# A change to a kernel

A Trainium2 kernel in raw Bass. Each change is traced through the code before it is run; then its result is given, and at the end why.

## The inputs

From the reference program:

~~~python
D_MODEL = 1024
BATCH = 1
SEQ = 1024
DEPTH = 1
PLE_DIM = 256
MIX_WIDTH = D_MODEL
HG_WIDTH = D_MODEL // 2
HG_HEADS = 4
HG_DK = HG_WIDTH // HG_HEADS
HG_DV = HG_WIDTH // HG_HEADS
HG_CHUNK = 64
SB_WIDTH = MIX_WIDTH - HG_WIDTH
SB_HEADS = 8
SB_DH = SB_WIDTH // SB_HEADS
SB_BLOCK = 128
D_FF = -(-8 * D_MODEL // (3 * 256)) * 256
IN_COLS = 4 * HG_WIDTH + 3 * SB_WIDTH
EPS = 1e-6
CHUNK = 64
Q_BLOCK = 128
NEG_INF = -1e30
MLA_HEADS = 8
MLA_Q_RANK = 256
MLA_KV_RANK = 128
MLA_NOPE = 64
MLA_ROPE = 32
MLA_QK = MLA_NOPE + MLA_ROPE
MLA_V = 64
ROPE_THETA = 10000.0
DIFF_HEADS = 4
DIFF_QK = 64
DIFF_V = 2 * DIFF_QK
MIX_WIDTH_2 = MLA_HEADS * MLA_V + DIFF_HEADS * DIFF_V
NUM_BUCKETS = 32
MAX_DISTANCE = 1024
D_FF_2 = 2816
CONV_WIDTH = 3
OFF_Q_LAT = 0
OFF_KV_LAT = OFF_Q_LAT + MLA_Q_RANK
OFF_K_ROPE = OFF_KV_LAT + MLA_KV_RANK
OFF_DIFF_Q = OFF_K_ROPE + MLA_ROPE
OFF_DIFF_K = OFF_DIFF_Q + DIFF_HEADS * 2 * DIFF_QK
OFF_DIFF_V = OFF_DIFF_K + DIFF_HEADS * 2 * DIFF_QK
def setup_inputs(seed=0):
    out = dict(first_inputs(seed))
    for name, value in second_inputs(seed + 1).items():
        if name != "x":
            out[name + "_2"] = value
    return out
def setup_inputs(seed=0):
    import zlib
    import numpy as np
    out = dict(_drawn_inputs(seed))
    spreads = {}
    factors = {'q_lat_norm_g_2': 8.0,
     'kv_lat_norm_g_2': 7.899,
     'mla_q_norm_g_2': 8.0,
     'mla_k_norm_g_2': 8.0,
     'lambda_q2_2': 8.0,
     'lambda_k2_2': 8.0,
     'conv_b_2': 26.901,
     'ple_norm_g_2': 31.027,
     'diff_q_norm_g_2': 6.134,
     'diff_k_norm_g_2': 5.247,
     'lambda_q1_2': 5.697,
     'lambda_k1_2': 3.512,
     'diff_out_norm_g_2': 5.261,
     'ffn_norm_g_2': 3.408}
    for name, (base, spread) in spreads.items():
        noise = np.random.default_rng([zlib.crc32(name.encode()), seed]).standard_normal(out[name].shape)
        drawn = base * np.exp(spread * noise) if base else spread * noise
        out[name] = jnp.asarray(drawn.astype(out[name].dtype))
    for name, factor in factors.items():
        out[name] = (out[name] * factor).astype(out[name].dtype)
    return out
~~~

## The kernel

This version passes the check below. Parts that the changes do not touch are left out, as marked.

~~~python
import math
from contextlib import ExitStack, contextmanager
import numpy as np
import concourse.bass as bass
from concourse import mybir
F32 = mybir.dt.float32
F32R = mybir.dt.float32r
U8 = mybir.dt.uint8
ACT = mybir.ActivationFunctionType
ALU = mybir.AluOpType
AX = mybir.AxisListType
P = 128
T = 1024
D = 1024
KT = D // P
TT = T // P
HALF = 512
# ... lines 18 to 20 left out
SB_DH = 64
PAIRS = 512 // (2 * SB_DH)
FF_TILES = 2816 // P
MLA_H, MLA_NOPE, MLA_ROPE = 8, 64, 32
MLA_QK = MLA_NOPE + MLA_ROPE
DIFF_H = 4
# ... lines 27 to 30 left out
LEVELS = [64, 32, 16, 8, 4, 2, 1]
class Count:
    def __init__(self, prog, name, by=1):
        self.sem = prog.ctx.enter_context(prog.nc.semaphore(name))
        self.name, self.by, self.const, self.rate, self.reg = name, by, 0, 0, None
        prog.counts[name] = self
    def inc(self, ins):
        ins.then_inc(self.sem, self.by)
        self.const += self.by
        return self.now()
    def now(self):
        return (self, self.const, self.rate, self.reg)
# ... lines 43 to 45 left out
        self.count = Count(prog, "done_" + name)
# ... lines 47 to 72 left out
    def did(self, ins):
        return self.count.inc(ins)
class Prog:
    def __init__(self, nc, ctx, rates):
        self.nc, self.ctx, self.counts, self.rates = nc, ctx, {}, rates
# ... lines 78 to 82 left out
        self.sp = Engine(self, nc.sync, "sp")
        self.engines = [self.pe, self.act, self.dve, self.pool, self.sp]
        self.compute = [self.pe, self.act, self.dve, self.pool]
    def meet(self, extra=()):
        t = [e.count.now() for e in self.compute] + [c.now() for c in extra]
        for e in self.engines:
            e.need(*t)
    @contextmanager
    def loop(self, n):
        key = self.loops
        self.loops += 1
        rate = self.rates.get(key, {})
        start = {k: c.const for k, c in self.counts.items()}
        with self.nc.Fori(0, n, 1) as i:
            for e in self.engines:
                e.seen = {}
            for k, c in self.counts.items():
                c.rate, c.reg = rate.get(k, 0), i
                if c.rate and c.const == 0:
                    pass
            yield i
        for e in self.engines:
            e.seen = {}
        got = {k: c.const - start.get(k, 0) for k, c in self.counts.items()}
        if key in self.rates:
            assert {k: v for k, v in got.items() if v} == {k: v for k, v in rate.items() if v}
        self.rates[key] = got
        for k, c in self.counts.items():
            c.const = start.get(k, 0) + n * got[k]
            c.rate, c.reg = 0, None
class Stream:
    def __init__(self, pr, dram, sb):
        self.pr, self.dram = pr, dram
        self.raw = [sb(f"w_raw{s}", [P, UNIT], F32) for s in range(RING)]
        self.hi = [sb(f"w_hi{s}", [P, UNIT], F32R) for s in range(RING)]
        self.lo = [sb(f"w_lo{s}", [P, UNIT], F32R) for s in range(RING)]
# ... lines 119 to 125 left out
        pr = self.pr
# ... lines 127 to 129 left out
        pr = self.pr
        pr.act.need(self.loaded[s].now(), self.used[s].now())
        hi = self.hi_done[s].inc(pr.act.e.activation(self.hi[s][:], self.raw[s][:], ACT.Copy))
# ... lines 133 to 147 left out
class Kernel:
# ... lines 149 to 153 left out
    def sb(self, ctx, name, shape, dt=F32):
        return ctx.enter_context(self.nc.sbuf_tensor(name, shape, dt))
    def dma(self, dst, src):
        self.n_dma += 1
        c = Count(self.pr, f"dma_{self.n_dma}", 16)
        return c.inc(self.pr.sp.e.dma_start(dst, src))
# ... lines 160 to 168 left out
    def split_to(self, hi, lo, src, after=(), src_ps=None):
        pr = self.pr
        pr.act.need(*after)
        h = pr.act.did(pr.act.e.activation(hi, src, ACT.Copy))
        pr.dve.need(*after, h)
        return h, pr.dve.did(pr.dve.e.tensor_tensor(lo, src, hi.bitcast(F32), ALU.subtract))
# ... lines 175 to 180 left out
    def token_rstd(self, r, sums, dim, after):
        pr = self.pr
        pr.act.need(*after)
        t = pr.act.did(pr.act.e.activation(r, sums, ACT.Sqrt, scale=1.0 / dim, bias=self.eps[:, 0:1]))
        pr.dve.need(t)
        return pr.dve.did(pr.dve.e.reciprocal(r, r))
    def spread_rows(self, r, r_done, diag, out):
        pr = self.pr
# ... lines 189 to 200 left out
    def prepare(self, src, gain, UH, UL, sq=None, after=()):
        pr = self.pr
# ... lines 203 to 235 left out
    def pair(self, p):
        return self.PS[:, 2 * p:2 * p + 2, :].rearrange("p a b -> p (a b)")
# ... lines 238 to 242 left out
    def product(self, index, UH, UL, kt=KT, width=P):
        pr, st = self.pr, self.st
        s = st.take(index)
        p, last = self.channels(s, UH, UL, range(kt), lambda k: slice(k * P, k * P + width), width)
        return p, st.give(s, last), s
    def channels(self, s, UH, UL, ks, cols, width=P):
# ... lines 249 to 258 left out
        pr, st = self.pr, self.st
# ... lines 260 to 282 left out
        pr, st = self.pr, self.st
# ... lines 284 to 307 left out
        nc, pr, a = self.nc, self.pr, self.a
        self.n_dma = 0
        self.turn = 0
        sb = lambda n, s, dt=F32: self.sb(ctx, n, s, dt)
        self.PS = ctx.enter_context(nc.psum_tensor("PS", [P, 8, HALF], F32))
        self.free = [Count(pr, f"psum_free{p}") for p in range(4)]
        self.st = Stream(pr, a["weights"], sb)
        self.H = sb("H", [P, KT, T])
# ... lines 316 to 322 left out
        self.ident = sb("ident", [P, P])
# ... lines 324 to 327 left out
        ready = [pr.dve.did(nc.vector.memset(self.ones[:], 1.0)),
                 pr.pool.did(nc.gpsimd.memset(first[:, 0:1], 0.0)),
                 pr.dve.did(nc.vector.memset(self.eps[:], EPS))]
# ... lines 331 to 337 left out
    def g(self, name):
        at, n = self.at[name]
        return self.gains[:, at:at + n]
# ... lines 341 to 351 left out
        return [self.sb(ctx, f"u_{x}_{tag}", [P, KT, T], F32R) for x in ("hi", "lo")]
    def normed_input(self, gain, UH, UL, scratch, rows, after=None):
        pr = self.pr
# ... lines 355 to 358 left out
    def first_mixer(self, ctx):
        pr, H = self.pr, self.H
        big = self.sb(ctx, "mixer1", [P, 12, T])
        rows = self.sb(ctx, "mixer1_rows", [P, T])
        with ExitStack() as c:
            UH, UL = self.operand(c, "1")
# ... lines 365 to 378 left out
    def hgrn(self, ctx, big):
        pr, H, PS = self.pr, self.H, self.PS
# ... lines 381 to 385 left out
        scores = self.sb(ctx, "hg_scores", [P, TT, P])
# ... lines 387 to 412 left out
        with pr.loop(HGH) as j:
# ... lines 414 to 508 left out
            for c in range(1, TT):
                if c > 1:
                    dve.need(st)
                    st = dve.did(dve.e.scalar_tensor_tensor(
# ... lines 513 to 515 left out
                mm = pe.e.matmul(self.pair(2)[:, chunks[c]], x_t[0][:, chunks[c]], kk[:, chunks[c - 1]],
# ... lines 517 to 521 left out
        for t, tk in enumerate(chunks):
            tile = e_t[t % 2][:, 0:HALF].rearrange("p (k c) -> p k c", c=P)
            act.need(act.count.now())
            s = act.did(act.e.activation(tile, H[:, 0:4, tk], ACT.Square, accum_out=self.sums[:, t:t + 1]))
        s = self.token_rstd(self.rt2[:], self.sums[:], HG, (s,))
        used = [None, None]
        for k in range(HGH):
            act.need(used[k % 2])
            gate = act.did(act.e.activation(x_t[k % 2], big[:, k, :], ACT.Silu))
            dve.need(gate, s)
            for t, tk in enumerate(chunks):
# ... lines 533 to 543 stand in the diff
                z = scores(n, items[n])
            n = step - 2
            if 0 <= n < N:
                pe.need(ready[n], copied.get(n - 1))
                for b in range(blocks(items[n])):
                    cols = slice(b * P, (b + 1) * P)
                    mm = pe.e.transpose(self.pair(2)[:, cols], a_buf[n % na][:, cols], self.ident[:])
# ... lines 551 to 559 stand in the diff
                av[n] = pe.did(mm)
            n = step - 1
            if 0 <= n < N:
                ready[n] = after(n, items[n], mid[n])
            n = step - 2
            if 0 <= n < N:
                cols = slice(0, blocks(items[n]) * P)
                e = copier(n) if copier else act
                e.need(turned[n], av.get(n - nt))
                if e is act:
                    i = e.e.activation(at_buf[n % nt][:, cols], self.pair(2)[:, cols], ACT.Copy)
                else:
                    i = e.e.tensor_copy(at_buf[n % nt][:, cols], self.pair(2)[:, cols])
                copied[n] = e.did(i)
            n = step
            if n < N:
                mid[n] = before(n, items[n], z, turned.get(n - na))
# ... lines 577 to 582 stand in the diff
    def score(self, pair, cols, qh, ql, kh, kl):
        for ps, c0, n in self.banks_of(pair, cols):
            mm = self.mm3([ps], qh, ql, [kh[:, c0:c0 + n]], [kl[:, c0:c0 + n]], True, True)
        return self.pr.pe.did(mm)
    def stick_breaking(self, ctx, big):
# ... lines 588 to 594 stand in the diff
        at_buf = [sb(f"sb_at{i}", [P, T]) for i in range(2)]
        strict, loose = sb("sb_strict", [P, P]), sb("sb_loose", [P, P])
# ... lines 597 to 616 stand in the diff
                act.need(z, scanned.get(n - 2), free)
                o = act.did(act.e.activation(om[w][:, 0:cols], ps, ACT.Sigmoid, scale=-scale))
                b = read[n] = act.did(act.e.activation(bt[:, 0:cols], ps, ACT.Sigmoid, scale=scale))
                pool.need(o, weighed.get(n - 2))
                o = pool.did(pool.e.tensor_tensor(om[w][:, diag], om[w][:, diag], strict[:], ALU.mult))
                pool.need(b, o)
                pool.did(pool.e.tensor_tensor(om[w][:, diag], om[w][:, diag], loose[:], ALU.add))
# ... lines 624 to 630 stand in the diff
                r = scanned[n] = dve.did(dve.e.tensor_tensor_scan(
                    back(rem[w]), back(om[w]), back(om[w]), 1.0, ALU.mult, ALU.bypass))
                e = pool if n % 3 == 0 else dve
                e.need(r, masked)
                weighed[n] = e.did(e.e.tensor_tensor(
# ... lines 636 to 647 stand in the diff
        with ExitStack() as c:
            Y = self.sb(c, "mix1", [P, KT, T])
            UH, UL = self.operand(c, "o1")
            rows, s0, s1 = (self.sb(c, f"o1_t{k}", [P, T]) for k in range(3))
            for t in range(TT):
                tk = slice(t * P, (t + 1) * P)
                act.need(act.count.now())
                s = act.did(act.e.activation(s0[:, 0:HALF].rearrange("p (k c) -> p k c", c=P), H[:, 4:8, tk],
                                             ACT.Square, accum_out=self.sums[:, t:t + 1]))
            r = self.token_rstd(self.rt[:], self.sums[:], HG, (s,))
            dve.need(r)
            scaled = []
            for k in range(4, 8):
                for t in range(TT):
                    tk = slice(t * P, (t + 1) * P)
# ... lines 663 to 675 left out
        pr = self.pr
        act, dve, pe = pr.act, pr.dve, pr.pe
        for k, src in enumerate(slots):
# ... lines 679 to 686 left out
    def scaled_parts(self, hi, lo, src, gain, after, free=None):
        pr = self.pr
        act, dve = pr.act, pr.dve
        act.need(after)
        h = act.did(act.e.activation(hi, src, ACT.Copy, scale=gain))
        dve.need(h, after)
        i = dve.e.scalar_tensor_tensor(lo, src, gain, hi.bitcast(F32), ALU.mult, ALU.subtract)
        return [h, free.inc(i) if free else dve.did(i)]
    def add_normed(self, Y, gain, rows, s0, s1):
        pr, H = self.pr, self.H
        act, dve, pool, pe = pr.act, pr.dve, pr.pool, pr.pe
        sq, used = [s0[:], s1[:]], [None, None]
# ... lines 699 to 718 left out
    def feed_forward(self, conv):
        pr, H, st, PS = self.pr, self.H, self.st, self.PS
        act, dve, pool, pe = pr.act, pr.dve, pr.pool, pr.pe
        tag = "f2" if conv else "f1"
        with ExitStack() as c:
            UH, UL = self.operand(c, tag)
# ... lines 725 to 806 left out
    def ple(self, p_dram, norm):
        pr, H, st = self.pr, self.H, self.st
        act, dve, pool, pe = pr.act, pr.dve, pr.pool, pr.pe
        tag = "p2" if norm else "p1"
        with ExitStack() as c:
            UH, UL = self.operand(c, tag)
            PP = self.sb(c, f"{tag}_pp", [P, KT, T])
# ... lines 814 to 838 left out
            def step(j, w, index):
# ... lines 840 to 852 left out
                done = dve.did(dve.e.tensor_tensor(H[:, j, :], H[:, j, :], t, ALU.add))
# ... lines 854 to 861 left out
            for j in range(2 * RING, KT):
                step(j, j % 2, g0 + j)
            pr.meet(self.free)
    def second_mixer(self):
        pr, H = self.pr, self.H
        with ExitStack() as c:
            res = self.sb(c, "mixer2", [P, 16, T])
# ... lines 869 to 895 stand in the diff
            dve.need(done)
            self.free[p].inc(dve.e.tensor_tensor(H[:, j, :], H[:, j, :], self.pair(p), ALU.add))
            st.split(s)
        with pr.loop(2) as i:
            self.turn = 0
            for j in range(RING):
                step(i * RING + j, i * RING + (g0 + j))
        st.g = g0 + 2 * RING
# ... lines 904 to 927 stand in the diff
        dve.did(dve.e.memset(self.gout8[:], 1.0))
        dve.need(dve.count.now())
        dve.did(dve.e.tensor_scalar(self.gout8[:, 0:DIFF_H], self.g("diff_out_norm_g_2").to_broadcast([P, DIFF_H]),
# ... lines 931 to 934 left out
        pe.need(dve.count.now())
        t = pe.did(pe.e.matmul(PS[:, 0, 0:2], self.ones[:], lam2[:], start=True, stop=True))
# ... lines 937 to 947 left out
        lines = self.nc.dram_tensor("bias_lines", (DIFF_H, P, BIAS_LEN), F32)
        pe.need(*ins)
        dve.need(*ins)
        wrote = []
        for h in range(DIFF_H):
            dve.need(pe.count.now())
            t = dve.did(dve.e.tensor_scalar(spread[:], self.ones[0:NBUCKET, :], table[:, h:h + 1], None, ALU.mult))
            pe.need(t, act.count.now())
            pe.e.matmul(PS[:, 2, :], spread[:], bucket0[:, 0:HALF], start=True, stop=True)
            pe.e.matmul(PS[:, 3, :], spread[:], bucket0[:, HALF:T], start=True, stop=True)
# ... lines 958 to 1001 stand in the diff
                    ps = self.pair(m)
                    dve.need(z[m], free, weights.get(n - 3))
# ... lines 1004 to 1010 stand in the diff
                    act.need(t2)
                    ls.append(act.did(act.e.activation(pb[:, 0:cols], pb[:, 0:cols], ACT.Exp,
# ... lines 1013 to 1019 stand in the diff
                t3 = dve.did(dve.e.reciprocal(small[:, s, 4:6], small[:, s, 2:4]))
                dve.need(t3)
                t4 = dve.did(dve.e.tensor_scalar(small[:, s, 6:7], small[:, s, 5:6], nlam[:], small[:, s, 2:3],
                                                 ALU.mult, ALU.mult))
                dve.need(t4)
# ... lines 1025 to 1048 stand in the diff
        sb = lambda n, s, dt=F32: self.sb(ctx, n, s, dt)
        W = TT * MLA_QK
# ... lines 1051 to 1057 stand in the diff
        rg = sb("mla_rope_gain", [P, 2, MLA_ROPE])
        ngain = sb("mla_nope_gain", [P, 2])
        small = sb("mla_small", [P, 4, 4])
        norms = sb("mla_norms", [P, 2, TT])
        rt = sb("mla_latent_r", [P, 2, TT])
        tmp = sb("mla_tmp", [P, 2, TT, MLA_ROPE])
        ins = [self.dma(rope[:].rearrange("p a b c -> p (a b c)"), self.a["rope"]),
               self.dma(rg[:].rearrange("p a b -> p (a b)"), self.a["rope_gain"].partition_broadcast(P))]
# ... lines 1066 to 1071 left out
        with ExitStack() as c:
            LH, LL = (self.sb(c, f"mla_l{x}", [P, 3, T], F32R) for x in "hl")
            sq = [res[:, 4, :], res[:, 5, :]]
            for n, (first, count, name) in enumerate(((0, 2, "q_lat_norm_g_2"), (2, 1, "kv_lat_norm_g_2"))):
                src = [res[:, 12 + first + k, :] for k in range(count)]
                s = self.prepare(src, self.g(name), LH[:, first:first + count, :], LL[:, first:first + count, :],
                                 sq=sq)
                self.token_rstd(rt[:, n, :], PS[:, 7, 0:TT], count * P, (s,))
                pr.meet(self.free)
            for t in range(TT):
                mm = pe.e.transpose(PS[:, 6, t * MLA_ROPE:(t + 1) * MLA_ROPE],
# ... lines 1083 to 1088 left out
            for t in range(TT):
                tk = slice(t * P, (t + 1) * P)
                p = self.claim()
                for b in range(2):
                    for k, s in enumerate((s0, s1)):
# ... lines 1094 to 1098 left out
                        if t == TT - 1 and b == 1:
                            done = st.give(s, mm)
                if t < TT - 1:
                    done = pe.did(mm)
# ... lines 1103 to 1111 left out
            for t in range(TT):
                tk = slice(t * P, (t + 1) * P)
                p = self.claim()
                for b in range(2):
                    cols, out = slice(b * 512, (b + 1) * 512), PS[:, 2 * p + b, :]
                    pe.e.matmul(out, LH[:, 2, tk], st.hi[s][:, cols], start=True, stop=False)
                    pe.e.matmul(out, LH[:, 2, tk], st.lo[s][:, cols], start=False, stop=False)
                    mm = pe.e.matmul(out, LL[:, 2, tk], st.hi[s][:, cols], start=False, stop=True)
                done = st.give(s, mm) if t == TT - 1 else pe.did(mm)
                act.need(done)
                act.did(act.e.activation(kt[:, :, t * MLA_NOPE:(t + 1) * MLA_NOPE],
                                         PS[:, 2 * p, :].rearrange("p (h c) -> p h c", c=MLA_NOPE),
                                         ACT.Copy, scale=rt[:, 1, t:t + 1]))
                self.free[p].inc(act.e.activation(V[:, :, tk], PS[:, 2 * p + 1, :].rearrange(
# ... lines 1126 to 1134 stand in the diff
            a, b = slice(0, HALF_R), slice(HALF_R, MLA_ROPE)
            cos, sin = rope[:, 0], rope[:, 1]
            e.need(e.count.now())
            t = e.did(e.e.tensor_tensor(x, x, gain.unsqueeze(1).to_broadcast([P, TT, MLA_ROPE]), ALU.mult))
            e.need(t)
            e.did(e.e.tensor_tensor(tmp[:, 0, :, a], x[:, :, b], sin, ALU.mult))
            e.did(e.e.tensor_tensor(tmp[:, 0, :, b], x[:, :, a], sin, ALU.mult))
            e.did(e.e.tensor_tensor(tmp[:, 1, :, a], x[:, :, a], cos, ALU.mult))
            t = e.did(e.e.tensor_tensor(tmp[:, 1, :, b], x[:, :, b], cos, ALU.mult))
            e.need(t)
            e.did(e.e.tensor_tensor(x[:, :, a], tmp[:, 1, :, a], tmp[:, 0, :, a], ALU.subtract))
            return e.did(e.e.tensor_tensor(x[:, :, b], tmp[:, 1, :, b], tmp[:, 0, :, b], ALU.add))
        t = act.did(act.e.activation(tmp[:, 0], kr[:], ACT.Square))
# ... lines 1148 to 1212 stand in the diff
BIAS_LEN = T + P - 1
def build_program(nc, rates, a, gains, out):
    k = Kernel.__new__(Kernel)
# ... lines 1216 to 1218 left out
def _lay(inp):
# ... lines 1220 to 1231 left out
    def rows(w, k):
        return [w[k * P:(k + 1) * P]]
    def small(w):
# ... lines 1235 to 1280 left out
    cols, at = [], 0
# ... lines 1282 to 1319 left out
    half = MLA_ROPE // 2
# ... lines 1321 to 1336 left out
    for _ in range(2):
# ... lines 1338 to 1344 left out
~~~

## The check

Each version is built for the chip and then run in the instruction-level simulator with its race detector on. The run must end, and the outputs must be finite and agree with the reference within bounds. A version can fail by a data race, a semaphore race, a deadlock, NaN or inf, wrong values, a read of memory that it has not written, or a refusal by the build. The simulator fills memory that was never written with NaN and refuses most reads of bytes that still belong to an earlier tile.

## Change 1, to the kernel above

~~~diff
--- before.py
+++ after.py
@@ -533,11 +533,13 @@
                 m = dve.did(dve.e.scalar_tensor_tensor(H[:, k, tk], H[:, k, tk], self.rt2[:, t:t + 1],
                                                        x_t[k % 2][:, tk], ALU.mult, ALU.mult))
             used[k % 2] = m
-    def attend(self, items, blocks, scores, before, after, v, evac, a_buf, at_buf, wide=P, copier=None):
+    def attend(self, items, blocks, scores, before, after, v, evac, a_buf, at_buf, wide=P, copier=None, side=()):
         pr, PS = self.pr, self.PS
         act, dve, pe = pr.act, pr.dve, pr.pe
         N, na, nt = len(items), len(a_buf), len(at_buf)
+        bank = PS[:, 6, 0:wide]
         mid, ready, turned, copied, av, out = {}, {}, {}, {}, {}, {}
+        side = iter(side)
         for step in range(N + 3):
             n = step
             if n < N:
@@ -551,9 +553,8 @@
                 turned[n] = pe.did(mm)
             n = step - 3
             if 0 <= n < N:
-                bank = PS[:, 6 + n % 2, 0:wide]
                 nb = blocks(items[n])
-                pe.need(copied[n], out.get(n - 2))
+                pe.need(copied[n], out.get(n - 1))
                 for b in range(nb):
                     mm = pe.e.matmul(bank, at_buf[n % nt][:, b * P:(b + 1) * P], v(items[n], b),
                                      start=b == 0, stop=b == nb - 1)
@@ -577,6 +578,9 @@
             n = step - 3
             if 0 <= n < N:
                 out[n] = evac(n, items[n], bank, av[n])
+            next(side, None)
+        for _ in side:
+            pass
     def banks_of(self, pair, cols):
         return [(self.PS[:, 2 * pair + h, 0:min(HALF, cols - h * HALF)], h * HALF, min(HALF, cols - h * HALF))
                 for h in range(2) if cols > h * HALF]
@@ -588,7 +592,7 @@
         pr, H, PS = self.pr, self.H, self.PS
         act, dve, pool, pe = pr.act, pr.dve, pr.pool, pr.pe
         sb = lambda n, s, dt=F32: self.sb(ctx, n, s, dt)
-        QH, QL, KH, KL = (sb(f"sb_{n}", [P, T], F32R) for n in ("qh", "ql", "kh", "kl"))
+        parts = [[sb(f"sb_{n}{s}", [P, T], F32R) for n in ("qh", "ql", "kh", "kl")] for s in range(2)]
         om = [sb(f"sb_om{i}", [P, T]) for i in range(2)]
         be = [sb(f"sb_beta{i}", [P, T]) for i in range(4)]
         rem = [sb(f"sb_rem{i}", [P, T + 1]) for i in range(2)]
@@ -597,20 +601,37 @@
         dve.need(self.dma(strict[:], self.a["strict"]))
         dve.did(dve.e.tensor_scalar(loose[:], strict[:], -1.0, 1.0, ALU.mult, ALU.add))
         scale = SB_DH ** -0.5
-        with pr.loop(PAIRS) as i:
+        ready, scored = {}, {}
+        def prepare(pair, s):
+            qh, ql, kh, kl = parts[s]
+            free = scored.get(s)
+            q = self.split_to(qh[:], ql[:], big[:, pair, :], after=(free,))
+            yield
+            ready[s] = [*q, *self.split_to(kh[:], kl[:], big[:, pair + 4, :], after=(free,))]
+            yield
+        for _ in prepare(0, 0):
+            pass
+        with pr.loop(PAIRS // 2) as i:
             pr.meet()
-            ready = [self.split_to(QH[:], QL[:], big[:, i, :]), self.split_to(KH[:], KL[:], big[:, i + 4, :])]
-            pe.need(*[list(r) for r in ready])
-            items = [(hh, t) for hh in range(2) for t in range(TT)]
+            ready.clear()
+            scored.clear()
+            items = [(s, hh, t) for s in range(2) for hh in range(2) for t in range(TT)]
             read, scanned, weighed = {}, {}, {}
+            def side():
+                yield from prepare(i * 2 + 1, 1)
+                for _ in range(2 * TT):
+                    yield
+                yield from prepare(2 - i * 2, 0)
             def scores(n, item):
-                hh, t = item
+                s, hh, t = item
+                qh, ql, kh, kl = parts[s]
                 rows = slice(hh * SB_DH, (hh + 1) * SB_DH)
-                pe.need(read.get(n - 2))
+                pe.need(read.get(n - 2), ready.get(s))
                 tk = slice(t * P, (t + 1) * P)
-                return self.score(n % 2, (t + 1) * P, QH[rows, tk], QL[rows, tk], KH[rows, :], KL[rows, :])
+                scored[s] = self.score(n % 2, (t + 1) * P, qh[rows, tk], ql[rows, tk], kh[rows, :], kl[rows, :])
+                return scored[s]
             def before(n, item, z, free):
-                w, cols = n % 2, (item[1] + 1) * P
+                w, cols = n % 2, (item[2] + 1) * P
                 bt = be[n % 4]
                 diag = slice(cols - P, cols)
                 ps = self.pair(w)[:, 0:cols]
@@ -624,7 +645,7 @@
                 pool.did(pool.e.tensor_tensor(bt[:, diag], bt[:, diag], strict[:], ALU.mult))
                 return pool.did(pool.e.memset(rem[w][:, cols:cols + 1], 1.0))
             def after(n, item, masked):
-                w, cols = n % 2, (item[1] + 1) * P
+                w, cols = n % 2, (item[2] + 1) * P
                 bt = be[n % 4]
                 dve.need(masked, weighed.get(n - 2))
                 back = lambda ap: ap[:, 0:cols][:, ::-1]
@@ -636,12 +657,14 @@
                     bt[:, 0:cols], bt[:, 0:cols], rem[w][:, 1:cols + 1], ALU.mult))
                 return weighed[n]
             def v(item, b):
-                return big[:, i + 8, b * P + item[0] * SB_DH:b * P + (item[0] + 1) * SB_DH]
+                s, hh, _ = item
+                return big[:, i * 2 + (8 + s), b * P + hh * SB_DH:b * P + (hh + 1) * SB_DH]
             def evac(n, item, bank, done):
-                hh, t = item
+                s, hh, t = item
                 dve.need(done)
-                return dve.did(dve.e.tensor_copy(H[:, i + 4, t * P + hh * SB_DH:t * P + (hh + 1) * SB_DH], bank))
-            self.attend(items, lambda it: it[1] + 1, scores, before, after, v, evac, be, at_buf, wide=SB_DH)
+                return dve.did(dve.e.tensor_copy(H[:, i * 2 + (4 + s), t * P + hh * SB_DH:t * P + (hh + 1) * SB_DH], bank))
+            self.attend(items, lambda it: it[2] + 1, scores, before, after, v, evac, be, at_buf, wide=SB_DH,
+                        side=side())
     def first_output(self):
         pr, H = self.pr, self.H
         act, dve = pr.act, pr.dve
@@ -869,27 +892,33 @@
             with ExitStack() as cu:
                 UH, UL = self.operand(cu, "2")
                 rows = self.sb(cu, "mixer2_rows", [P, T])
+                kept = self.nc.dram_tensor("h_kept", (KT, P, T), F32)
+                self.h_kept = [self.dma(kept.ap()[k], H[:, k, :]) for k in range(KT)]
                 self.normed_input("attn_norm_g_2", UH, UL, [res[:, 0, :], res[:, 1, :]], rows[:])
                 self.project(4, UH, UL, lambda j: res[:, j + 12, :], rows[:])
                 for first in (0, 4, 8):
                     self.project_tokens(UH, UL, res[:, first:first + 4, :])
                 pr.meet(self.free)
+            for e in pr.engines:
+                e.need(*self.h_kept)
             with ExitStack() as cd:
                 self.differential(cd, res)
             pr.meet(self.free)
             with ExitStack() as cm:
                 self.mla(cm, res)
             pr.meet(self.free)
+            h_back = [self.dma(H[:, k, :], kept.ap()[k]) for k in range(KT)]
             with ExitStack() as co:
-                self.second_output(co, res)
+                self.second_output(co, res, h_back)
             pr.meet(self.free)
-    def second_output(self, ctx, res):
+    def second_output(self, ctx, res, h_back):
         pr, H, st = self.pr, self.H, self.st
         dve = pr.dve
         UH, UL = self.operand(ctx, "o2")
         self.turn = 0
         self.to_channels([res[:, k, :] for k in range(KT)], self.gout8, UH, UL, [None] * KT)
         pr.meet(self.free)
+        dve.need(*h_back)
         g0 = st.g
         def step(j, index):
             p, done, s = self.product(index, UH, UL)
@@ -904,24 +933,34 @@
         self.turn = 0
         for j in range(2 * RING, KT):
             step(j, g0 + j)
-    def head_parts(self, src, d, hi, lo, gain, after, p):
-        pr = self.pr
+    def head_parts(self, src, d, hi, lo, gain, after, free):
+        pr, bank = self.pr, self.PS[0:d, 7, :]
         pe = pr.pe
-        pe.need(after, self.free[p].now())
-        for t in range(TT):
-            mm = pe.e.transpose(self.pair(p)[0:d, t * P:(t + 1) * P], src[:, t * d:(t + 1) * d], self.ident[:])
-        mm = pe.did(mm)
-        return self.scaled_parts(hi, lo, self.pair(p)[0:d], gain, mm, self.free[p])
+        pr.act.need(free)
+        pr.dve.need(free)
+        for half in range(2):
+            pe.need(after, self.bank7)
+            for t in range(4):
+                x = src[:, (4 * half + t) * d:(4 * half + t + 1) * d]
+                mm = pe.e.transpose(bank[:, t * P:(t + 1) * P], x, self.ident[:])
+            mm = self.turned = pe.did(mm)
+            cols = slice(half * HALF, (half + 1) * HALF)
+            self.bank7 = self.scaled_parts(hi[:, cols], lo[:, cols], bank, gain, mm)
+            yield
+        return self.bank7
     def differential(self, ctx, res):
         pr, PS = self.pr, self.PS
         act, dve, pool, pe = pr.act, pr.dve, pr.pool, pr.pe
         sb = lambda n, s, dt=F32: self.sb(ctx, n, s, dt)
-        QH, QL, KH, KL = (sb(f"df_{n}", [P, T], F32R) for n in ("qh", "ql", "kh", "kl"))
-        toep = sb("df_bias", [P, T])
-        pm = [sb(f"df_p{i}", [P, T]) for i in range(6)]
+        sets = [[sb(f"df_{n}{s}", [P, T], F32R) for n in ("qh", "ql", "kh", "kl")] for s in range(2)]
+        toep = [sb(f"df_bias{s}", [P, T]) for s in range(2)]
+        pm = [self.H[:, k, :] for k in range(6)]
+        staged = [self.H[:, 6, :], self.H[:, 7, :]]
+        squares = sb("df_squares", [P, T])[:]
         at_buf = [sb(f"df_at{i}", [P, T]) for i in range(2)]
         small = sb("df_small", [P, 4, 8])
         norms = sb("df_norms", [P, 2, 2 * TT])
+        out_norm = sb("df_out_norm", [P, TT])
         gq, lam2, nlam = sb("df_gq", [P, 1]), sb("df_lam2", [P, 2]), sb("df_nlam", [P, 1])
         scale = 64 ** -0.5
         dve.did(dve.e.tensor_scalar(gq[:], self.g("diff_q_norm_g_2"), scale, None, ALU.mult))
@@ -958,44 +997,83 @@
             t = pe.did(pe.e.matmul(PS[:, 4, 0:rest], spread[:], bucket1, start=True, stop=True))
             w = 2 + 2 * (h % 2)
             act.need(t, wrote[h - 2] if h > 1 else None)
-            act.did(act.e.activation(pm[w][:], self.pair(1), ACT.Copy))
+            act.did(act.e.activation(pm[w], self.pair(1), ACT.Copy))
             t = act.did(act.e.activation(pm[w + 1][:, 0:rest], PS[:, 4, 0:rest], ACT.Copy))
             pr.sp.need(t)
-            wrote.append([self.dma(lines.ap()[h, :, 0:T], pm[w][:]),
+            wrote.append([self.dma(lines.ap()[h, :, 0:T], pm[w]),
                           self.dma(lines.ap()[h, :, T:BIAS_LEN], pm[w + 1][:, 0:rest])])
         for e in (act, dve, pr.sp):
             e.need(*wrote)
         bias_in = Count(pr, "df_bias_in", 16)
         toeplitz = bass.AP(lines, P - 1, [[P * BIAS_LEN, DIFF_H], [BIAS_LEN - 1, P], [1, T]])
-        with pr.loop(DIFF_H) as h:
-            pr.meet(self.free)
-            bias = bias_in.inc(pr.sp.e.dma_start(toep[:], toeplitz[h]))
-            for n, (src, gain, hi, lo) in enumerate(((res[:, h, :], gq[:], QH, QL),
-                                                     (res[:, h + 4, :], self.g("diff_k_norm_g_2"), KH, KL))):
-                sq, x = pm[2 * n], pm[2 * n + 1]
-                groups = lambda ap: ap.rearrange("p (g c) -> p g c", c=64)
-                t = act.did(act.e.activation(sq[:], src, ACT.Square))
-                dve.need(t)
-                t = dve.did(dve.e.tensor_reduce(norms[:, n, :], groups(sq[:]), AX.X, ALU.add))
-                r = self.token_rstd(norms[:, n, :], norms[:, n, :], 64, (t,))
-                dve.need(r)
+        ready, scored, biased = {}, {}, {}
+        groups = lambda ap: ap.rearrange("p (g c) -> p g c", c=64)
+        self.bank7 = self.turned = None
+        def prepare(h, s):
+            pr.sp.need(biased.get(s))
+            bias = bias_in.inc(pr.sp.e.dma_start(toep[s][:], toeplitz[h]))
+            src = [res[:, h, :], res[:, h + 4, :]]
+            act.need(self.turned, dve.count.now())
+            sq = [act.did(act.e.activation(staged[n], src[n], ACT.Square)) for n in range(2)]
+            for n in range(2):
+                dve.need(sq[n], dve.count.now())
+                t = dve.did(dve.e.tensor_reduce(norms[:, n, :], groups(staged[n]), AX.X, ALU.add))
+            yield
+            r = self.token_rstd(norms[:], norms[:], 64, (t,))
+            dve.need(r)
+            scaled = []
+            for n in range(2):
                 rb = norms[:, n, :].unsqueeze(2).to_broadcast([P, 2 * TT, 64])
-                m = dve.did(dve.e.tensor_tensor(groups(x[:]), groups(src), rb, ALU.mult))
-                parts = self.head_parts(x[:], P, hi[:], lo[:], gain, m, n)
-                pe.need(*parts)
-                act.need(*parts)
-                dve.need(*parts)
-            dve.need(bias)
-            read, weights = {}, {}
-            def scores(n, t):
+                scaled.append(dve.did(dve.e.tensor_tensor(groups(staged[n]), groups(src[n]), rb, ALU.mult)))
+                yield
+            qh, ql, kh, kl = sets[s]
+            free = scored.get(s)
+            q = yield from self.head_parts(staged[0], P, qh, ql, gq[:], scaled[0], free)
+            k = yield from self.head_parts(staged[1], P, kh, kl, self.g("diff_k_norm_g_2"), scaled[1], free)
+            ready[s] = [bias, *scaled, *q, *k]
+        def out_normed(h, done):
+            act.need(done, dve.count.now())
+            t = act.did(act.e.activation(squares, res[:, h, :], ACT.Square))
+            yield
+            dve.need(t, dve.count.now())
+            t = dve.did(dve.e.tensor_reduce(out_norm[:], squares.rearrange("p (g c) -> p g c", c=P),
+                                            AX.X, ALU.add))
+            r = self.token_rstd(out_norm[:], out_norm[:], P, (t,))
+            yield
+            dve.need(r)
+            o3 = res[:, h, :].rearrange("p (g c) -> p g c", c=P)
+            dve.did(dve.e.tensor_tensor(o3, o3, out_norm[:].unsqueeze(2).to_broadcast([P, TT, P]), ALU.mult))
+        for _ in prepare(0, 0):
+            pass
+        with pr.loop(DIFF_H // 2) as i:
+            pr.meet(self.free + [bias_in])
+            ready.clear()
+            scored.clear()
+            biased.clear()
+            self.bank7 = self.turned = None
+            read, weights, put = {}, {}, {}
+            items = [(0, t) for t in range(TT)] + [(1, t) for t in reversed(range(TT))]
+            def side():
+                yield from prepare(i * 2 + 1, 1)
+                for _ in range(TT - 7):
+                    yield
+                yield from prepare(2 - i * 2, 0)
+                yield from out_normed(i * 2, put[0])
+            def scores(n, item):
+                s, t = item
+                qh, ql, kh, kl = sets[s]
                 out = []
+                pe.need(ready.get(s))
                 for m in range(2):
                     rows, tk = slice(64 * m, 64 * m + 64), slice(t * P, (t + 1) * P)
                     pe.need(read.get((n - 1, m)))
-                    out.append(self.score(m, (t + 1) * P, QH[rows, tk], QL[rows, tk], KH[rows, :], KL[rows, :]))
+                    out.append(self.score(m, (t + 1) * P, qh[rows, tk], ql[rows, tk], kh[rows, :], kl[rows, :]))
+                scored[s] = out[1]
                 return out
-            def before(n, t, z, free):
+            def before(n, item, z, free):
+                head, t = item
                 cols, w, s = (t + 1) * P, n % 3, n % 4
+                dve.need(ready.get(head))
                 ls = []
                 for m in range(2):
                     pb = pm[2 * w + m]
@@ -1004,7 +1082,8 @@
                     t0 = dve.did(dve.e.memset(ps[0:64, cols - 64:cols], -1e30))
                     dve.need(t0)
                     t1 = read[(n, m)] = dve.did(dve.e.tensor_tensor(
-                        pb[:, 0:cols], ps[:, 0:cols], toep[:, (TT - 1 - t) * P:T], ALU.add))
+                        pb[:, 0:cols], ps[:, 0:cols], toep[head][:, (TT - 1 - t) * P:T], ALU.add))
+                    biased[head] = t1
                     dve.need(t1)
                     t2 = dve.did(dve.e.tensor_reduce(small[:, s, m:m + 1], pb[:, 0:cols], AX.X, ALU.max,
                                                      negate=True))
@@ -1013,7 +1092,8 @@
                                                        bias=small[:, s, m:m + 1],
                                                        accum_out=small[:, s, 2 + m:3 + m])))
                 return ls
-            def after(n, t, ls):
+            def after(n, item, ls):
+                t = item[1]
                 cols, w, s = (t + 1) * P, n % 3, n % 4
                 p0, p1 = pm[2 * w], pm[2 * w + 1]
                 dve.need(*ls)
@@ -1025,24 +1105,17 @@
                 weights[n] = dve.did(dve.e.scalar_tensor_tensor(
                     p0[:, 0:cols], p1[:, 0:cols], small[:, s, 6:7], p0[:, 0:cols], ALU.mult, ALU.add))
                 return weights[n]
-            def evac(n, t, bank, done):
-                dve.need(done, self.q_done)
-                return dve.did(dve.e.tensor_scalar(res[:, h, t * P:(t + 1) * P], bank, small[:, n % 4, 4:5], None,
+            def evac(n, item, bank, done):
+                head, t = item
+                dve.need(done)
+                put[head] = dve.did(dve.e.tensor_scalar(res[:, i * 2 + head, t * P:(t + 1) * P], bank, small[:, n % 4, 4:5], None,
                                                    ALU.mult))
-            self.q_done = parts
-            self.attend(list(range(TT)), lambda t: t + 1, scores, before, after,
-                        lambda t, b: res[:, h + 8, b * P:(b + 1) * P], evac,
-                        [pm[0], pm[2], pm[4]], at_buf)
-            dve.need(dve.count.now())
-            act.need(dve.count.now(), act.count.now())
-            t = act.did(act.e.activation(pm[1][:], res[:, h, :], ACT.Square))
-            dve.need(t)
-            t = dve.did(dve.e.tensor_reduce(norms[:, 0, 0:TT], pm[1][:].rearrange("p (g c) -> p g c", c=P),
-                                            AX.X, ALU.add))
-            r = self.token_rstd(norms[:, 0, 0:TT], norms[:, 0, 0:TT], P, (t,))
-            dve.need(r)
-            o3 = res[:, h, :].rearrange("p (g c) -> p g c", c=P)
-            dve.did(dve.e.tensor_tensor(o3, o3, norms[:, 0, 0:TT].unsqueeze(2).to_broadcast([P, TT, P]), ALU.mult))
+                return put[head]
+            self.attend(items, lambda it: it[1] + 1, scores, before, after,
+                        lambda it, b: res[:, i * 2 + (8 + it[0]), b * P:(b + 1) * P], evac,
+                        [pm[0], pm[2], pm[4]], at_buf, side=side())
+            for _ in out_normed(i * 2 + 1, put[1]):
+                pass
     def mla(self, ctx, res):
         pr, PS, st = self.pr, self.PS, self.st
         act, dve, pool, pe = pr.act, pr.dve, pr.pool, pr.pe
@@ -1051,7 +1124,7 @@
         HALF_R = MLA_ROPE // 2
         V = res[:, 8:12, :]
         qt = sb("mla_q", [P, MLA_H, W])
-        kt = sb("mla_k", [P, MLA_H, TT * MLA_NOPE])
+        kt = res[:, 12:16, :].rearrange("p s (a c) -> p (s a) c", a=2)
         kr = sb("mla_kr", [P, TT, MLA_ROPE])
         krope_sq = sb("mla_kr_sq", [P, TT])
         rope = sb("mla_rope", [P, 2, TT, HALF_R])
@@ -1126,9 +1199,10 @@
                     "p (k c) -> p k c", c=P), ACT.Copy, scale=rt[:, 1, t:t + 1]))
             st.split(s)
             pr.meet(self.free)
-        QH, QL, KH, KL = (sb(f"mla_{n}", [P, T], F32R) for n in ("qh", "ql", "kh", "kl"))
-        pm = [res[:, 12, :], res[:, 13, :], res[:, 14, :]]
-        at_buf = [res[:, 15, :], sb("mla_at", [P, T])[:]]
+        sets = [[sb(f"mla_{n}{s}", [P, T], F32R) for n in ("qh", "ql", "kh", "kl")] for s in range(2)]
+        pm = [self.H[:, k, :] for k in range(3)]
+        at_buf = [self.H[:, 3, :], self.H[:, 4, :]]
+        staged = [self.H[:, 5, :], self.H[:, 6, :]]
         scale = MLA_QK ** -0.5
         R = slice(0, MLA_QK)
         def rotate(e, x, gain):
@@ -1148,65 +1222,86 @@
         dve.need(t)
         dve.did(dve.e.tensor_reduce(krope_sq[:], tmp[:, 0], AX.X, ALU.add))
         rotate(dve, kr[:], rg[:, 1])
-        with pr.loop(MLA_H // 2) as i:
-            for hh in range(2):
-                pr.meet(self.free)
-                q3 = qt[:, i * 2 + hh, :].rearrange("p (g c) -> p g c", c=MLA_QK)
-                k3 = kt[:, i * 2 + hh, :].rearrange("p (g c) -> p g c", c=MLA_NOPE)
-                sq = [pm[0].rearrange("p (g c) -> p g c", c=P)[:, :, 0:MLA_QK],
-                      pm[1].rearrange("p (g c) -> p g c", c=P)[:, :, 0:MLA_NOPE]]
-                x = [pm[2][:, 0:W].rearrange("p (g c) -> p g c", c=MLA_QK),
-                     at_buf[0][:, 0:W].rearrange("p (g c) -> p g c", c=MLA_QK)]
-                sk = act.did(act.e.activation(sq[1], k3, ACT.Square))
-                sq_ = act.did(act.e.activation(sq[0], q3, ACT.Square))
-                dve.need(sk)
-                t = dve.did(dve.e.tensor_reduce(norms[:, 1, :], sq[1], AX.X, ALU.add))
-                dve.need(t)
-                t = dve.did(dve.e.tensor_tensor(norms[:, 1, :], norms[:, 1, :], krope_sq[:], ALU.add))
-                dve.need(sq_)
-                tq = dve.did(dve.e.tensor_reduce(norms[:, 0, :], sq[0], AX.X, ALU.add))
-                r = self.token_rstd(norms[:], norms[:], MLA_QK, (t, tq))
-                dve.need(r)
-                rb = lambda n, d: norms[:, n, :].unsqueeze(2).to_broadcast([P, TT, d])
-                dve.did(dve.e.tensor_tensor(x[1][:, :, 0:MLA_NOPE], k3, rb(1, MLA_NOPE), ALU.mult))
-                m = dve.did(dve.e.tensor_tensor(x[1][:, :, MLA_NOPE:MLA_QK], kr[:], rb(1, MLA_ROPE), ALU.mult))
-                kp = self.head_parts(at_buf[0], MLA_QK, KH[R], KL[R], ngain[R, 1:2], m, 1)
-                mq = dve.did(dve.e.tensor_tensor(x[0], q3, rb(0, MLA_QK), ALU.mult))
-                dve.need(mq)
-                m = rotate(dve, x[0][:, :, MLA_NOPE:MLA_QK], rg[:, 0])
-                qp = self.head_parts(pm[2], MLA_QK, QH[R], QL[R], ngain[R, 0:1], m, 0)
-                for e in (pe, act, dve):
-                    e.need(*kp, *qp)
-                read = {}
-                def scores(n, t):
-                    pe.need(read.get(n - 2))
-                    tk = slice(t * P, (t + 1) * P)
-                    return self.score(n % 2, (t + 1) * P, QH[R, tk], QL[R, tk], KH[R, :], KL[R, :])
-                def before(n, t, z, free):
-                    cols, w = (t + 1) * P, n % 4
-                    ps = self.pair(n % 2)
-                    dve.need(z)
-                    t0 = dve.did(dve.e.memset(ps[0:64, cols - 64:cols], -1e30))
-                    dve.need(t0)
-                    mx = dve.did(dve.e.tensor_reduce(small[:, w, 0:1], ps[:, 0:cols], AX.X, ALU.max, negate=True))
-                    dve.need(mx)
-                    mx = dve.did(dve.e.tensor_scalar(small[:, w, 1:2], small[:, w, 0:1], scale, None, ALU.mult))
-                    act.need(mx, free)
-                    read[n] = act.did(act.e.activation(pm[n % 3][:, 0:cols], ps[:, 0:cols], ACT.Exp, scale=scale,
-                                                       bias=small[:, w, 1:2], accum_out=small[:, w, 2:3]))
-                    return read[n]
-                def after(n, t, e):
-                    dve.need(e)
-                    w = n % 4
-                    return dve.did(dve.e.reciprocal(small[:, w, 3:4], small[:, w, 2:3]))
-                def evac(n, t, bank, done):
-                    dve.need(done)
-                    return dve.did(dve.e.tensor_scalar(
-                        res[:, i + 4, t * P + hh * 64:t * P + (hh + 1) * 64], bank, small[:, n % 4, 3:4], None,
-                        ALU.mult))
-                self.attend(list(range(TT)), lambda t: t + 1, scores, before, after,
-                            lambda t, b: V[:, i, b * P + hh * 64:b * P + (hh + 1) * 64], evac, pm, at_buf, wide=64,
-                            copier=lambda n: dve if n % 2 else act)
+        ready, scored = {}, {}
+        self.bank7 = self.turned = None
+        def prepare(h, s):
+            q3 = qt[:, h, :].rearrange("p (g c) -> p g c", c=MLA_QK)
+            k3 = kt[:, h, :].rearrange("p (g c) -> p g c", c=MLA_NOPE)
+            x = [a[:, 0:W].rearrange("p (g c) -> p g c", c=MLA_QK) for a in staged]
+            act.need(self.turned, dve.count.now())
+            sk = act.did(act.e.activation(x[1][:, :, 0:MLA_NOPE], k3, ACT.Square))
+            sq = act.did(act.e.activation(x[0], q3, ACT.Square))
+            dve.need(sk, dve.count.now())
+            t = dve.did(dve.e.tensor_reduce(norms[:, 1, :], x[1][:, :, 0:MLA_NOPE], AX.X, ALU.add))
+            dve.need(t)
+            t = dve.did(dve.e.tensor_tensor(norms[:, 1, :], norms[:, 1, :], krope_sq[:], ALU.add))
+            dve.need(sq)
+            tq = dve.did(dve.e.tensor_reduce(norms[:, 0, :], x[0], AX.X, ALU.add))
+            yield
+            r = self.token_rstd(norms[:], norms[:], MLA_QK, (t, tq))
+            dve.need(r)
+            rb = lambda n, d: norms[:, n, :].unsqueeze(2).to_broadcast([P, TT, d])
+            dve.did(dve.e.tensor_tensor(x[1][:, :, 0:MLA_NOPE], k3, rb(1, MLA_NOPE), ALU.mult))
+            mk = dve.did(dve.e.tensor_tensor(x[1][:, :, MLA_NOPE:MLA_QK], kr[:], rb(1, MLA_ROPE), ALU.mult))
+            dve.did(dve.e.tensor_tensor(x[0], q3, rb(0, MLA_QK), ALU.mult))
+            yield
+            mq = rotate(dve, x[0][:, :, MLA_NOPE:MLA_QK], rg[:, 0])
+            yield
+            qh, ql, kh, kl = (a[R] for a in sets[s])
+            free = scored.get(s)
+            kp = yield from self.head_parts(staged[1], MLA_QK, kh, kl, ngain[R, 1:2], mk, free)
+            qp = yield from self.head_parts(staged[0], MLA_QK, qh, ql, ngain[R, 0:1], mq, free)
+            ready[s] = [*kp, *qp]
+        def round_of(i, last):
+            pr.meet(self.free)
+            ready.clear()
+            scored.clear()
+            self.bank7 = self.turned = None
+            read = {}
+            def side():
+                yield from prepare(i * 2 + 1, 1)
+                if not last:
+                    yield
+                    yield from prepare(i * 2 + 2, 0)
+            def scores(n, item):
+                s, t = item
+                qh, ql, kh, kl = (a[R] for a in sets[s])
+                pe.need(read.get(n - 2), ready.get(s))
+                tk = slice(t * P, (t + 1) * P)
+                scored[s] = self.score(n % 2, (t + 1) * P, qh[:, tk], ql[:, tk], kh, kl)
+                return scored[s]
+            def before(n, item, z, free):
+                cols, w = (item[1] + 1) * P, n % 4
+                ps = self.pair(n % 2)
+                dve.need(z)
+                t0 = dve.did(dve.e.memset(ps[0:64, cols - 64:cols], -1e30))
+                dve.need(t0)
+                mx = dve.did(dve.e.tensor_reduce(small[:, w, 0:1], ps[:, 0:cols], AX.X, ALU.max, negate=True))
+                dve.need(mx)
+                mx = dve.did(dve.e.tensor_scalar(small[:, w, 1:2], small[:, w, 0:1], scale, None, ALU.mult))
+                act.need(mx, free)
+                read[n] = act.did(act.e.activation(pm[n % 3][:, 0:cols], ps[:, 0:cols], ACT.Exp, scale=scale,
+                                                   bias=small[:, w, 1:2], accum_out=small[:, w, 2:3]))
+                return read[n]
+            def after(n, item, e):
+                dve.need(e)
+                w = n % 4
+                return dve.did(dve.e.reciprocal(small[:, w, 3:4], small[:, w, 2:3]))
+            def evac(n, item, bank, done):
+                hh, t = item
+                dve.need(done)
+                return dve.did(dve.e.tensor_scalar(
+                    res[:, i + 4, t * P + hh * 64:t * P + (hh + 1) * 64], bank, small[:, n % 4, 3:4], None,
+                    ALU.mult))
+            self.attend([(0, t) for t in range(TT)] + [(1, t) for t in reversed(range(TT))], lambda it: it[1] + 1,
+                        scores, before, after,
+                        lambda it, b: V[:, i, b * P + it[0] * 64:b * P + (it[0] + 1) * 64], evac, pm, at_buf,
+                        wide=64, copier=lambda n: dve if n % 2 else act, side=side())
+        for _ in prepare(0, 0):
+            pass
+        with pr.loop(MLA_H // 2 - 1) as i:
+            round_of(i, last=False)
+        round_of(MLA_H // 2 - 1, last=True)
     def store(self):
         pr = self.pr
         pr.sp.need(*[self.dma(self.out_ap[k], self.H[:, k, :]) for k in range(KT)])
~~~

### Trace

1. The hunks, in diff order.
- `attend`: the AV product uses only PSUM bank 6 and waits `out.get(n - 1)`. A `side` generator advances once per step.
- `stick_breaking`: two q/k sets, a loop of 2, 32 items. `prepare(0, 0)` runs before the loop.
- `second_mixer`: H is saved to DRAM `h_kept` and reloaded through `h_back`.
- `head_parts`: becomes a generator on bank 7, two halves of four transposes.
- `differential`: two sets, two `toep` tiles, `pm` and `staged` in H, and `bias_in` incremented twice per trip.
- `mla`: `kt` moves into res 12..15, scratch moves into H, and rounds are made of two heads.

2. Bank 6. Does the AV of item n overwrite an unread result? `pe.need(copied[n], out.get(n - 1))` runs at step n+3, and `out[n-1]` was set at step n+2. The single bank is safe. Pairs 0, 1 and 2 take banks 0..5, and bank 7 is left for preparation.

3. `stick_breaking` side calls. Call 0 does the q split; call 1 does the k split and sets `ready[1]`. Calls 2..17 idle, and call 18 starts `prepare(2 - i*2, 0)`. Items 0..15 use set 0, so `scored[0]` is item 15's last matmul by then. Item 16 reads set 1 after `ready.get(1)`. On trip 0 the next pair is 2; on trip 1 it is 0, an unused but in-range preparation.

4. `prepare(0, 0)` now precedes the loop's `pr.meet()`. Is `big` ready for ScalarE? The lines of `first_mixer` that would say are left out. The old loop called `pr.meet()` without `self.free`, and the `strict` DMA already ran before it, which fits an earlier full meet. No fault is shown.

5. Space. Stick breaking grows by four 4 KiB tiles, 16 KiB. Its printed tiles are then about 73 KiB beside `mixer1` at 48 and rows at 4, 125 KiB. The normed-input part of `second_mixer` holds 64 + 64 + 4 = 132 KiB beside the same permanent tiles, and it builds already. Differential trades six `pm` tiles for four parts, one `toep` and `squares`, so its large tiles balance. `mla` drops `kt` (16 KiB) and `mla_at` (4 KiB) and adds four parts (16 KiB).

6. H as scratch. Eight DMAs copy H out, each with its own semaphore, and every engine waits `self.h_kept` before `differential` writes `pm`. After the MLA meet, which includes SP, `h_back` reloads H. `dve.need(*h_back)` precedes `tensor_tensor(H[:, j, :], ...)`. The save and the restore are both ordered.

7. `head_parts`. PE waits `self.bank7`, the ACT and DVE results of the previous half, and DVE waits for ACT's `h`. The reads of bank 7 are therefore serial and precede the next transposes. Returning only the last half's pair suffices, because each counter rises in its engine's order. The part buffers are guarded by `free`, the last score on that set.

8. Differential side calls. `prepare` yields 1 + 2 + 2 + 2 = 7 times, on calls 0..6. Call 7 sets `ready[1]` and takes the one idle yield (`TT - 7` = 1). Item 8 at step 8 is the first of head 1, so `ready.get(1)` exists. Call 8 starts the next set 0. `biased[0]` is then item 7's bias add, the last read of `toep[0]`, so the overwrite is ordered.

9. `staged` and `norms`. `act.need(self.turned, dve.count.now())` covers the previous transposes and reductions before the squares. `token_rstd` waits for the second reduction, and `dve.need(r)` precedes the scaled writes. `out_normed(i*2, put[0])` begins on call 15; item 7 was evacuated at step 10, so `put[0]` is final. On trip 1, `prepare(0, 0)` reads res 0, which no instruction of that trip writes.

10. MLA. `kt` is `[P, 8, 512]` in res 12..15. The latents there were consumed into LH/LL before a meet, and the K-rope transposes precede the projections in PE order. `prepare` yields 7 times; call 7 sets `ready[1]` on both the looped and the last path. Set 0 is refilled from call 8, after item 7's scores. Staging lies in H 5 and 6, apart from `pm` 0..2 and `at_buf` 3..4. `rotate` opens with a wait on DVE's own count, which protects `tmp`.

11. `bias_in`. Before the loop one DMA brings it to 16, and `pr.meet(self.free + [bias_in])` waits 16 on trip 0. Call 0 issues DMA A into `toep[1]`, with the wait target 32. Call 8 issues DMA B into `toep[0]` on the same semaphore, target 48. Is B held until A has landed?

12. SP's only wait before B is `pr.sp.need(biased.get(s))`, item 7's DVE add. Before that add, DVE ran items of head 0, for which `ready.get(head)` is None because `ready.clear()` ran. DVE first waits 32 in `before` of item 8, after that add in program order. PE first waits 32 in `scores` of item 8, and nothing makes SP wait on it. No chain runs from A's completion to B's issue.

13. The wait at 32 can therefore be met by a mixture of A's and B's increments, with `toep[1]` not fully landed. The Trainium skill's DMA page says that completion is not FIFO per issuing engine, and that two in-flight DMAs sharing a semaphore let the earlier wait pass early. Does sharing the SP queue close this? By that page it does not. The old loop issued one bias DMA per trip and DVE waited for it in that trip, so two never overlapped. The new meet separates trips, not A from B. On trip 1 the same pair recurs with targets 64 and 80.

14. By usual timing A lands long before item 7, so data would come out right; the fault is one of ordering and rests on the detector. Elsewhere `dma` gives each transfer its own semaphore. The remaining buffer handoffs close. The forecast is a semaphore race on `df_bias_in` at the wait of item 8, with passing possible if the detector treats one queue's transfers as ordered.

Verdict before the run: it fails with a semaphore race (chance of passing: 46 in 100).

### Result

The version failed with a semaphore race.

~~~text
SemaphoreRace: SP (I-11468) increments semaphore 162:df_bias_in from 32 to 48 and is not ordered after PE (I-11328)'s wait for it >= 32, which can be met by SP (I-10517) (incremented it to 32) and also by this update: on hardware the wait may pass after either.
~~~

## Trying a fix

Steps 11 to 13 found it: I-11468 is DMA B (32 to 48), I-10517 is DMA A, I-11328 is PE's wait at item 8. SP must wait for A before issuing B. The last trip's B also stays unawaited after the loop, before `mla` reuses the space; mended too.

~~~diff
--- before.py
+++ after.py
@@ -1011,5 +1011,5 @@
         self.bank7 = self.turned = None
         def prepare(h, s):
-            pr.sp.need(biased.get(s))
+            pr.sp.need(biased.get(s), bias_in.now())
             bias = bias_in.inc(pr.sp.e.dma_start(toep[s][:], toeplitz[h]))
             src = [res[:, h, :], res[:, h + 4, :]]
@@ -1117,4 +1117,6 @@
             for _ in out_normed(i * 2 + 1, put[1]):
                 pass
+        for e in pr.engines:
+            e.need(bias_in.now())
     def mla(self, ctx, res):
         pr, PS, st = self.pr, self.PS, self.st
~~~

SP now waits for 32, then 64, before each B, so B follows the increments that PE's and DVE's waits counted. After the loop every engine waits for 80, which settles the unused load of `toep[0]`. No increment or byte is added, so loop rates stay equal, and A depends on nothing that B releases. The remaining risks are how the left-out `need` treats a count of 0 before the first load, and a fault in `mla` that this one hid. Chance of passing: 81 in 100.

The patched version passed the check.

The run confirms that the two hunks together pass; the patched version was not run on a chip. By the code they cure the fault, giving up A and B in flight together. The final wait was not tested alone, and reuse of the space by `mla` is likely, not printed. "A depends on nothing that B releases" is false on trip 1: the meet before A waits for 48, which trip 0's B supplies. That B is issued before the meet, so no deadlock follows. One semaphore per `toep` tile would also mend the race.

## Why change 1 failed

The rule for the `>=` waits and DMA increments here: an increment that a wait did not count must be ordered after that wait, or after the increments that it counted. In the old loop `dve.need(bias)` and the next trip's meet, which holds SP for DVE, gave that order. On a chip, the Trainium skill's DMA page says, two in-flight DMAs sharing a semaphore can let the earlier wait pass early, here leaving part of `toep[1]` stale. That harm is not run.

The trace in hindsight. The forecast was right. Steps 11 to 13 decided it; their targets 16, 32, 48, then 64 and 80, recount correctly.

Step 14 did not examine one handoff behind "The remaining buffer handoffs close." The last trip's `prepare(2 - i * 2, 0)` loads `toep[0]`, and no wait names its count: `pr.meet(self.free)` before `mla` omits `bias_in`, though `toep` has been released. Whether that DMA could overwrite a new tile was not traced here, and addresses are not printed. The patched version waits for it with `e.need(bias_in.now())` on every engine after the loop.

Step 14's "lands long before item 7" is a guess about timing. Step 4 and the K-rope part of step 10 rested on left-out lines. The result settles the detector doubt.

To carry over. When a change prefetches into a second buffer, check that each new DMA on a shared semaphore is ordered after the earlier waits on it, or after the increments that those waits counted; a wait for the previous DMA by the issuing engine is one way. Check also that the last unused prefetch is waited for before its space is used again.
